# A change to a kernel

A Trainium2 kernel in Tile. Each change is traced through the code before it is run; then its result is given, and at the end why.

## The inputs

From the reference program:

~~~python
D_MODEL = 1024
BATCH = 1
SEQ = 256
DEPTH = 2
PLE_DIM = 256
D_FF = 2816
EPS = 1e-6
ROPE_THETA = 500000.0
ROPE_FRACTION = 4
NEG_BIG = -1e30
A_HEAD_DIM = 64
A_HEADS_PER_GROUP = 4
A_GROUPS = ((128, 1), (512, 4), (2048, 16))
A_HEADS = A_HEADS_PER_GROUP * len(A_GROUPS)
A_WIDTH = A_HEADS * A_HEAD_DIM
A_OUT = A_HEADS_PER_GROUP * A_HEAD_DIM
B_HEADS = 8
B_DK = 128
B_DV = 96
B_QK_WIDTH = B_HEADS * B_DK
B_WIDTH = B_HEADS * B_DV
B_CHUNK = 32
C_HEADS = 6
C_NOPE = 128
C_ROPE = 64
C_V = 128
C_Q_RANK = 384
C_KV_RANK = 256
C_ROPE_THETA = 10000.0
C_WIDTH = C_HEADS * C_V
C_QBLOCK = 128
N_BRANCHES = 3
IN_SIZES = (A_WIDTH, A_WIDTH, A_WIDTH, B_QK_WIDTH, B_QK_WIDTH, B_WIDTH, B_WIDTH, C_Q_RANK, C_KV_RANK, C_ROPE, N_BRANCHES * D_MODEL)
IN_WIDTH = sum(IN_SIZES)
kernel_name = 'hybrid_gated_parallel_mixer_trunk'
F32 = jnp.float32
_drawn_inputs = setup_inputs
def setup_inputs(seed: int = 0) -> dict:
    key = jax.random.key(seed)
    ks = jax.random.split(key, 32)
    L = DEPTH
    D = D_MODEL
    def w(k, shape, fan_in):
        return jax.random.normal(k, shape, F32) * fan_in ** -0.5
    def gain(k, shape):
        return 1.0 + 0.05 * jax.random.normal(k, shape, F32)
    return {
        'x': jax.random.normal(ks[0], (BATCH, SEQ, D), F32),
        'p': jax.random.normal(ks[1], (DEPTH, BATCH, SEQ, PLE_DIM), F32),
        'norm_ffn1': gain(ks[2], (L, D)),
        'w_ffn1_up': w(ks[3], (L, D, 2 * D_FF), D),
        'w_ffn1_down': w(ks[4], (L, D_FF, D), D_FF),
        'norm_mix': gain(ks[5], (L, D)),
        'w_in': w(ks[6], (L, D, IN_WIDTH), D),
        'b_lb_logits': 0.1 * jax.random.normal(ks[7], (L, B_QK_WIDTH), F32),
        'b_gnorm': gain(ks[8], (L, B_DV)),
        'c_q_norm': gain(ks[9], (L, C_Q_RANK)),
        'w_c_qb': w(ks[10], (L, C_Q_RANK, C_HEADS * (C_NOPE + C_ROPE)), C_Q_RANK),
        'c_kv_norm': gain(ks[11], (L, C_KV_RANK)),
        'w_c_kvb': w(ks[12], (L, C_KV_RANK, C_HEADS * (C_NOPE + C_V)), C_KV_RANK),
        'w_branch_a': w(ks[13], (L, A_OUT, D), A_OUT),
        'w_branch_b': w(ks[14], (L, B_WIDTH, D), B_WIDTH),
        'w_branch_c': w(ks[15], (L, C_WIDTH, D), C_WIDTH),
        'w_out': w(ks[16], (L, D, D), D),
        'norm_ffn2': gain(ks[17], (L, D)),
        'w_ffn2_up': w(ks[18], (L, D, 2 * D_FF), D),
        'w_ffn2_down': w(ks[19], (L, D_FF, D), D_FF),
        'norm_ple': gain(ks[20], (L, D)),
        'w_ple_gate': w(ks[21], (L, D, D), D),
        'w_ple_proj': w(ks[22], (L, PLE_DIM, D), PLE_DIM),
        'norm_final': gain(ks[23], (D,)),
    }
def setup_inputs(seed=0):
    import zlib
    import numpy as np
    out = dict(_drawn_inputs(seed))
    spreads = {}
    factors = {'b_gnorm': 2.72,
     'c_q_norm': 8.0,
     'c_kv_norm': 5.975,
     'norm_ple': 4.914,
     'b_lb_logits': 3.3}
    for name, (base, spread) in spreads.items():
        noise = np.random.default_rng([zlib.crc32(name.encode()), seed]).standard_normal(out[name].shape)
        drawn = base * np.exp(spread * noise) if base else spread * noise
        out[name] = jnp.asarray(drawn.astype(out[name].dtype))
    for name, factor in factors.items():
        out[name] = (out[name] * factor).astype(out[name].dtype)
    return out
~~~

## The kernel

This version passes the check below. Parts that the changes do not touch are left out, as marked.

~~~python
import numpy as np
import concourse.bacc as bacc
import concourse.bass as bass
import concourse.tile as tile
from concourse import mybir
from concourse.bass_utils import run_bass_kernel_spmd
F32 = mybir.dt.float32
F32R = mybir.dt.float32r
BF16 = mybir.dt.bfloat16
I32 = mybir.dt.int32
AF = mybir.ActivationFunctionType
OP = mybir.AluOpType
AX = mybir.AxisListType
DM, SEQ, DEPTH, DFF, PLE = 1024, 256, 2, 2816, 256
# ... lines 15 to 17 left out
FB = DFF // 256
OFF_AQ, OFF_BQ, OFF_BF, OFF_BI, OFF_BG, OFF_CQ, OFF_CKV, OFF_GATE = 0, 2304, 3328, 4352, 5120, 5888, 6272, 6592
A_SCALE = 64 ** -0.5
C_SCALE = 192 ** -0.5
INPUTS = ["x", "p", "norm_ffn1", "w_ffn1_up", "w_ffn1_down", "norm_mix", "w_in", "b_lb_logits", "b_gnorm",
          "c_q_norm", "w_c_qb", "c_kv_norm", "w_c_kvb", "w_branch_a", "w_branch_b", "w_branch_c", "w_out",
# ... lines 24 to 31 left out
def shape_consts():
# ... lines 33 to 40 left out
    mask_c = np.where(np.concatenate([d > -999, d >= 0], 1), f(0), f(NEG)).astype(f)
    reset = np.broadcast_to((np.arange(512) % 32 != 0).astype(f), (128, 512))
    cf = np.concatenate([np.eye(128, dtype=f), mask_a, mask_c, reset, rope_consts(16, 500000.0),
                         rope_consts(64, 10000.0)], 1)
# ... lines 45 to 50 stand in the diff
class Build:
    def __init__(self, nc, tc, a, pools):
        self.nc, self.tc, self.a = nc, tc, a
        self.__dict__.update(pools)
    def unit(self, ap, k, n):
        nc = self.nc
        m = k * n
        raw = self.wraw.tile([128, 1024], F32, name="raw")
        nc.sync.dma_start(raw[:, :m].rearrange("p (k n) -> p k n", k=k), ap)
        return self.split_unit(raw, k, n)
    def split_unit(self, raw, k, n):
        nc = self.nc
# ... lines 63 to 70 stand in the diff
    def mm3(self, out, ah, al, bh, bl, start, stop):
        mm = self.nc.tensor.matmul
        mm(out, ah, bh, start=start, stop=False)
        mm(out, ah, bl, start=False, stop=False)
        mm(out, al, bh, start=False, stop=stop)
    def hl(self, h, l, src, gain=None):
        nc = self.nc
        if gain is None:
            nc.scalar.copy(h, src)
            nc.vector.tensor_tensor(l, src, h.bitcast(F32), op=OP.subtract)
        else:
            nc.scalar.activation(h, src, AF.Copy, scale=gain)
            nc.vector.scalar_tensor_tensor(l, src, gain, h.bitcast(F32), op0=OP.mult, op1=OP.subtract)
    def rsqrt(self, out, ss, n, cols):
        nc = self.nc
        ms = self.small.tile([128, cols], F32, name="ms", tag="ms")
        nc.vector.tensor_scalar(ms, ss, 1.0 / n, EPS, op0=OP.mult, op1=OP.add)
        nc.gpsimd.tensor_tensor(out, ms, self.mhalf[:, :cols], op=OP.pow)
    def new_xt(self):
        self.xth = [self.act.tile([128, 8, 128], F32R, name=f"xth{t}", tag=f"xth{t}") for t in range(2)]
        self.xtl = [self.act.tile([128, 8, 128], F32R, name=f"xtl{t}", tag=f"xtl{t}") for t in range(2)]
    def to_xt(self, src, t, half, gcol):
        nc = self.nc
        pt = self.pt.tile([128, 4, 128], F32, name="pt")
        for k in range(4):
            nc.tensor.transpose(pt[:, k, :], src[:, half * 512 + k * 128:half * 512 + (k + 1) * 128], self.ident)
        s = slice(half * 4, half * 4 + 4)
        if gcol is None:
            self.hl(self.xth[t][:, s, :], self.xtl[t][:, s, :], pt)
        else:
            for k in range(4):
                kk = half * 4 + k
                self.hl(self.xth[t][:, kk, :], self.xtl[t][:, kk, :], pt[:, k, :],
                        gain=self.gains[:, gcol + kk:gcol + kk + 1])
    def norm_begin(self, gcol):
        self.gcol = gcol
        if gcol is not None:
# ... lines 108 to 113 stand in the diff
        if self.gcol is not None:
            self.to_xt(self.x[:, t, :], t, half, self.gcol)
        jk = self.tm.tile([128, 512], F32, name="jk", tag="tm")
        nc.scalar.activation(jk, xs, AF.Square, accum_out=self.ss[t][:, half:half + 1])
    def norm_finish(self, t):
        nc = self.nc
        s1 = self.small.tile([128, 1], F32, name="s1", tag="s1")
        nc.vector.tensor_tensor(s1, self.ss[t][:, 0:1], self.ss[t][:, 1:2], op=OP.add)
        self.rsqrt(self.rstd[t], s1, DM, 1)
    def xmm(self, out, t, k, rh, rl, start, stop):
        self.mm3(out, self.xth[t][:, k, :], self.xtl[t][:, k, :], rh, rl, start, stop)
    def ffn(self, wup, wdown, gcol_next, mid=None):
# ... lines 126 to 132 stand in the diff
                    acc[t, half] = self.acc.tile([128, 512], F32, name="acc", tag="acc")
                for f in range(2):
# ... lines 135 to 140 stand in the diff
            for q in range(4):
                raw = self.wraw.tile([128, 1024], F32, name="raw")
                r4 = raw.rearrange("p (k s c) -> p k s c", k=2, s=2)
                for s in range(2):
                    nc.sync.dma_start(r4[:, :, s, :], self.rows(wup, q * 256, 2, s * DFF + b * 256, 256))
                us.append(self.split_unit(raw, 2, 512))
            def up(q, t):
# ... lines 148 to 195 stand in the diff
        nc = self.nc
        pin = self.tm.tile([128, 2, 256], F32, name="pin", tag="tm")
        nc.scalar.dma_start(pin, self.a["p"][i].rearrange("(t p) c -> p t c", p=128))
        pt = self.pt.tile([128, 2, 256], F32, name="pt")
        for t in range(2):
            for k in range(2):
                nc.tensor.transpose(pt[:, k, t * 128:(t + 1) * 128], pin[:, t, k * 128:(k + 1) * 128], self.ident)
        hh = self.fh.tile([128, 2, 256], F32R, name="fh")
        ll = self.fl.tile([128, 2, 256], F32R, name="fl")
        self.hl(hh, ll, pt)
        self.pp = self.act.tile([128, 2, 1024], F32, name="pp", tag="merged")
        for half in range(2):
            u = self.unit(self.rows(self.a["w_ple_proj"][i], 0, 2, half * 512, 512), 2, 512)
            for t in range(2):
                ps = self.pu.tile([128, 512], F32, name="pu")
                for k in range(2):
                    self.mm3(ps, hh[:, k, t * 128:(t + 1) * 128], ll[:, k, t * 128:(t + 1) * 128],
                             u.h[:, k, :], u.l[:, k, :], k == 0, k == 1)
                nc.scalar.copy(self.pp[:, t, half * 512:(half + 1) * 512], ps)
# ... lines 215 to 234 stand in the diff
        for t in range(2):
            for q in range(4):
                for k in range(2):
                    self.xmm(pu[t][:, :n], t, q * 2 + k, us[q].h[:, k, :], us[q].l[:, k, :],
                             q == 0 and k == 0, q == 3 and k == 1)
            evac(t, pu[t][:, :n])
    def tmt(self, name):
        return self.tm.tile([128, 512], F32, name=name, tag="tm")
    def rope(self, v, heads, cs, t, r):
# ... lines 244 to 248 left out
        b = self.tmt("rb")[:, :heads * r].rearrange("p (h r) -> p h r", h=heads)
        nc.vector.tensor_tensor(b[:, :, 0:h], v[:, :, h:r], sn, op=OP.mult)
        nc.vector.tensor_tensor(b[:, :, h:r], v[:, :, 0:h], sp, op=OP.mult)
        nc.vector.tensor_tensor(v[:, :, 0:r], v[:, :, 0:r], cos, op=OP.mult)
        nc.vector.tensor_tensor(v[:, :, 0:r], v[:, :, 0:r], b, op=OP.add)
    def softmax_part(self, P, ps, mask, m, init):
        self.nc.vector.tensor_tensor_reduce(P, ps, mask, 1.0, init, OP.add, OP.max, m)
    def branch_a_in(self, w):
        nc = self.nc
        rstd = self.rstd
        self.aqk = self.ar1.tile([128, 12, 256], F32, name="aqk", tag="ar1a")
        self.av = self.ar1.tile([128, 2, 768], F32, name="av", tag="ar1b")
        def qk(j):
            def f(t, ps):
                tt = self.tmt("aq")
                nc.scalar.activation(tt, ps, AF.Copy, scale=rstd[t])
                self.rope(tt.rearrange("p (h d) -> p h d", h=8), 8, self.rope_a, t, 16)
                pt = self.pt.tile([128, 4, 128], F32, name="pt")
                for k in range(4):
                    nc.tensor.transpose(pt[:, k, :], tt[:, k * 128:(k + 1) * 128], self.ident)
                nc.scalar.copy(self.aqk[:, 4 * j:4 * j + 4, t * 128:(t + 1) * 128], pt)
            return f
        def vv(c0, n):
            def f(t, ps):
                nc.scalar.activation(self.av[:, t, c0:c0 + n], ps, AF.Copy, scale=rstd[t])
# ... lines 274 to 281 stand in the diff
        ya = self.tm.tile([128, 2, 256], F32, name="ya", tag="tm")
        for j in range(4):
            po = self.acc.tile([128, 2, 64], F32, name="po", tag="acc")
            st = self.small.tile([128, 8], F32, name="sta", tag="sta")
            PTs = []
            for n, (qt, kb) in enumerate(((0, 0), (1, 0), (1, 1))):
                ps = self.acc.tile([128, 3, 128], F32, name="psa", tag="acc")
                for g in range(3):
                    h = 4 * g + j
                    r = slice((h % 2) * 64, (h % 2) * 64 + 64)
                    mm(ps[:, g, :], self.aqk[r, h // 2, qt * 128:(qt + 1) * 128],
                       self.aqk[r, 6 + h // 2, kb * 128:(kb + 1) * 128], start=True, stop=True)
                P = self.pp_.tile([128, 384], F32, name="P", tag="P", bufs=3)
                init = NEG if n < 2 else st[:, 1:2]
                self.softmax_part(P, ps.rearrange("p g k -> p (g k)"), self.mask_a[:, 0 if qt == kb else 1, :],
                                  st[:, n:n + 1], init)
                PTs.append(P)
            nc.vector.tensor_scalar(st[:, 3:6], st[:, 0:3], -A_SCALE, None, op0=OP.mult)
            sm = self.small.tile([128, 6], F32, name="sma", tag="sma")
            for n in range(3):
                P = PTs[n]
                b = 3 if n == 0 else 5
                nc.scalar.activation(P, P, AF.Exp, bias=st[:, b:b + 1], scale=A_SCALE, accum_out=sm[:, n:n + 1])
            nc.vector.tensor_tensor(sm[:, 1:2], sm[:, 1:2], sm[:, 2:3], op=OP.add)
            nc.vector.reciprocal(sm[:, 3:5], sm[:, 0:2])
            for n, (qt, kb) in enumerate(((0, 0), (1, 0), (1, 1))):
                pt = self.pt.tile([128, 3, 128], F32, name="pt")
                for g in range(3):
                    nc.tensor.transpose(pt[:, g, :], PTs[n][:, g * 128:(g + 1) * 128], self.ident)
                PT = self.pp_.tile([128, 3, 128], F32, name="PT", tag="PT", bufs=2)
                if n == 1:
                    nc.vector.tensor_copy(PT, pt)
                else:
                    nc.scalar.copy(PT, pt)
                for g in range(3):
                    h = 4 * g + j
                    mm(po[:, qt, :], PT[:, g, :], self.av[:, kb, h * 64:(h + 1) * 64],
                       start=(g == 0 and n < 2), stop=(g == 2 and n != 1))
# ... lines 320 to 325 stand in the diff
                nc.tensor.transpose(pt[:, k, t * 128:(t + 1) * 128], ya[:, t, k * 128:(k + 1) * 128], self.ident)
# ... lines 327 to 346 stand in the diff
                nc.scalar.activation(vB[:, t, :], ps, AF.Copy, scale=rstd[t])
            def ev_g(t, ps):
                nc.scalar.activation(sgB[:, t, :], ps, AF.Silu, scale=rstd[t])
# ... lines 350 to 370 stand in the diff
                for hh in range(2):
                    c = 8 * i + h0 + hh
                    nc.vector.tensor_scalar(lf[:, hh, :], lf[:, hh, :], self.oml[:, c:c + 1], self.lb[:, c:c + 1],
                                            op0=OP.mult, op1=OP.add)
                nc.scalar.activation(lf, lf, AF.Ln)
                cum = lf.rearrange("p h l -> p (h l)")
                nc.vector.tensor_tensor_scan(cum, self.reset, cum, 0.0, OP.mult, OP.add)
                cv = cum.rearrange("p (c l) -> p c l", l=32)
                def e_tile(nm):
                    return self.ar2.tile([128, 512], F32, name=nm, tag=nm)
                e1, e2, e4 = e_tile("e1"), e_tile("e2"), e_tile("e4")
                e3 = cum
                nc.vector.tensor_tensor(e1.rearrange("p (c l) -> p c l", l=32), cv,
                                        cv[:, :, 15:16].to_broadcast([128, 16, 32]), op=OP.subtract)
                nc.vector.tensor_tensor(e4.rearrange("p (c l) -> p c l", l=32),
                                        cv[:, :, 31:32].to_broadcast([128, 16, 32]), cv, op=OP.subtract)
                nc.scalar.activation(e2, e1, AF.Exp, scale=-1.0)
# ... lines 388 to 392 left out
                for hh in range(2):
                    c = 8 * i + h0 + hh
                    s = slice(hh * 256, (hh + 1) * 256)
                    for e in (e2, e4):
                        nc.vector.scalar_tensor_tensor(e[:, s], sgn[pr][:, hh, :], self.oml[:, c:c + 1], e[:, s],
                                                       op0=OP.mult, op1=OP.mult)
                pt = self.pt.tile([128, 512], F32, name="pt")
                for hh in range(2):
                    for t in range(2):
                        nc.tensor.transpose(pt[:, (hh * 2 + t) * 128:(hh * 2 + t + 1) * 128],
                                            qt[t][:, (2 * pr + hh) * 128:(2 * pr + hh + 1) * 128], self.ident)
# ... lines 404 to 408 left out
                at = self.at[pr]
                nc.vector.copy_predicated(at, self.mask_b[:, None, :].to_broadcast([128, 4, 128]), pa)
                pt = self.pt.tile([128, 4, 128], F32, name="pt")
# ... lines 412 to 423 left out
                S = [self.ar2.tile([128, 7, 96], F32, name="S", tag="S", bufs=2) for hh in range(2)]
                for cc in range(7):
                    t, c = divmod(cc, 4)
                    for hh in range(2):
                        u = pU[c][:, hh * 2 + t, :]
                        if cc == 0:
                            nc.scalar.copy(S[hh][:, 0, :], u)
                        else:
                            nc.vector.scalar_tensor_tensor(S[hh][:, cc, :], S[hh][:, cc - 1, :],
                                                           ends[:, hh * 8 + cc:hh * 8 + cc + 1], u,
                                                           op0=OP.mult, op1=OP.add)
                po = self.acc.tile([128, 2, 2, 96], F32, name="pob", tag="acc")
                mm(po.rearrange("p t h d -> p (t h d)"), self.zero[:, 0:128], self.zero, start=True, stop=False,
                   skip_group_check=True)
                for hh in range(2):
                    vc = (2 * pr + hh) * 96
                    for t in range(2):
                        mm(po[:, t, hh, :], at[:, hh * 2 + t, :], vB[:, t, vc:vc + 96], start=False, stop=False,
                           skip_group_check=True)
                    for cc in range(1, 8):
                        t, c = divmod(cc, 4)
                        mm(po[32 * c:32 * c + 32, t, hh, :], e3[:, hh * 256 + cc * 32:hh * 256 + cc * 32 + 32],
                           S[hh][:, cc - 1, :], start=False, stop=(hh == 1 and cc == 7), skip_group_check=True,
                           tile_position=(0, 32 * c))
                sq = self.tmt("sq")
                nc.scalar.activation(sq[:, :384], po.rearrange("p t h d -> p (t h d)"), AF.Square)
                s4 = self.small.tile([128, 4], F32, name="s4", tag="s4")
                nc.vector.tensor_reduce(s4, sq[:, :384].rearrange("p (a d) -> p a d", d=96), axis=AX.X, op=OP.add)
                r4 = self.small.tile([128, 4], F32, name="r4", tag="r4")
                self.rsqrt(r4, s4, 96, 4)
                yv = ybt[:, :, pr * 192:(pr + 1) * 192].rearrange("p t (h d) -> p t h d", h=2)
                nc.vector.tensor_tensor(yv, po, r4.rearrange("p (t h) -> p t h", t=2).unsqueeze(3)
# ... lines 456 to 461 stand in the diff
                    yb.append((self.fh.tile([128, 2, 256], F32R, name="fh"),
                               self.fl.tile([128, 2, 256], F32R, name="fl")))
                pt = self.pt.tile([128, 256], F32, name="pt")
# ... lines 465 to 474 stand in the diff
        qh = [qha[:, 0, :], qha[:, 1, :], qhb[:, 0, :]]
        ql = [qla[:, 0, :], qla[:, 1, :], qlb[:, 0, :]]
        vh = [vh[:, 0, :], vh[:, 1, :]]
        vl = [vl[:, 0, :], vl[:, 1, :]]
        kpeT = self.ar1.tile([128, 256], F32, name="kpeT", tag="kpeT")
        gq, gk = self.g_cq + 3 * i, self.g_ckv + 2 * i
        def norm_t(src, n, gc, dh, dl, t):
            jk = self.tmt("jk")
# ... lines 483 to 486 left out
            nc.vector.tensor_scalar(src, src, r, None, op0=OP.mult)
            pt = self.pt.tile([128, 4, 128], F32, name="pt")
            for k in range(n // 128):
                nc.tensor.transpose(pt[:, k, :], src[:, k * 128:(k + 1) * 128], self.ident)
            for k in range(n // 128):
                s = slice(t * 128, (t + 1) * 128)
                self.hl(dh[k][:, s], dl[k][:, s], pt[:, k, :], gain=self.gains[:, gc + k:gc + k + 1])
        def ev_q(t, ps):
            tt = self.tmt("cq")
            nc.scalar.activation(tt[:, :384], ps, AF.Copy, scale=rstd[t])
            norm_t(tt[:, :384], 384, gq, qh, ql, t)
        def ev_kv(t, ps):
            tt = self.tmt("ckv")
            nc.scalar.activation(tt[:, :320], ps, AF.Copy, scale=rstd[t])
            self.rope(tt[:, 256:320].unsqueeze(1), 1, self.rope_c, t, 64)
            nc.vector.tensor_copy(tt[:, 320:384], tt[:, 256:320])
            pt = self.pt.tile([128, 128], F32, name="pt")
# ... lines 504 to 511 stand in the diff
        knT = self.ar1.tile([128, 6, 256], F32, name="knT", tag="ar1b")
        qpe = [self.tmt("qpe") for t in range(2)]
        for hd in range(6):
            u = self.unit(self.rows(self.a["w_c_qb"][i], 0, 3, hd * 192, 192), 3, 192)
            pu = self.pu.tile([128, 512], F32, name="pu")
            for k in range(3):
                self.mm3(pu[:, 0:256], u.h[:, k, 0:128], u.l[:, k, 0:128], qh[k], ql[k], k == 0, k == 2)
            for t in range(2):
                s = slice(t * 128, (t + 1) * 128)
                for k in range(3):
                    self.mm3(pu[:, 256 + t * 64:320 + t * 64], qh[k][:, s], ql[k][:, s],
                             u.h[:, k, 128:192], u.l[:, k, 128:192], k == 0, k == 2)
            nc.scalar.copy(qnT[:, hd, :], pu[:, 0:256])
            for t in range(2):
                nc.vector.tensor_copy(qpe[t][:, hd * 64:(hd + 1) * 64], pu[:, 256 + t * 64:320 + t * 64])
        qpeT = self.ar1.tile([128, 3, 256], F32, name="qpeT", tag="qpeT")
        for t in range(2):
            self.rope(qpe[t][:, :384].rearrange("p (h d) -> p h d", h=6), 6, self.rope_c, t, 64)
            pt = self.pt.tile([128, 3, 128], F32, name="pt")
# ... lines 531 to 536 stand in the diff
            ul = u.l.rearrange("p k (h s d) -> p k h s d", h=2, s=2)
            pu = self.pu.tile([128, 2, 256], F32, name="pu")
            for hh in range(2):
                for k in range(2):
                    self.mm3(pu[:, hh, :], uh[:, k, hh, 0, :], ul[:, k, hh, 0, :], vh[k], vl[k],
                             k == 0, k == 1)
            nc.scalar.copy(knT[:, 2 * h2:2 * h2 + 2, :], pu)
            pu = self.pu.tile([128, 2, 2, 128], F32, name="pu")
            for t in range(2):
                s = slice(t * 128, (t + 1) * 128)
# ... lines 547 to 553 stand in the diff
            P = self.pp_.tile([128, 384], F32, name="P", tag="P", bufs=3)
            st = self.small.tile([128, 8], F32, name="stc", tag="stc")
            for qt in range(2):
                o = ps[:, qt * 128:128 + qt * 256]
                mm(o, qnT[:, hd, qt * 128:(qt + 1) * 128], knT[:, hd, 0:128 * (qt + 1)], start=True, stop=False)
                mm(o, qpeT[r, hd // 2, qt * 128:(qt + 1) * 128], kpeT[r, 0:128 * (qt + 1)], start=False, stop=True)
                self.softmax_part(P[:, qt * 128:128 + qt * 256], o, self.mask_c[:, 128 - 128 * qt:256],
                                  st[:, qt:qt + 1], NEG)
            nc.vector.tensor_scalar(st[:, 2:4], st[:, 0:2], -C_SCALE, None, op0=OP.mult)
            for qt in range(2):
                s = slice(qt * 128, 128 + qt * 256)
                nc.scalar.activation(P[:, s], P[:, s], AF.Exp, bias=st[:, 2 + qt:3 + qt], scale=C_SCALE,
                                     accum_out=st[:, 4 + qt:5 + qt])
            nc.vector.reciprocal(st[:, 6:8], st[:, 4:6])
            for qt in range(2):
                s = slice(qt * 128, 128 + qt * 256)
                nc.vector.tensor_scalar(P[:, s], P[:, s], st[:, 6 + qt:7 + qt], None, op0=OP.mult)
            pt = self.pt.tile([128, 3, 128], F32, name="pt")
            for n in range(3):
                nc.tensor.transpose(pt[:, n, :], P[:, n * 128:(n + 1) * 128], self.ident)
            PT = self.pp_.tile([128, 3, 128], F32, name="PT", tag="PT", bufs=2)
            nc.scalar.copy(PT, pt)
            po = self.acc.tile([128, 256], F32, name="poc", tag="acc")
            mm(po, vC[:, 0, hd * 128:(hd + 1) * 128], PT[:, 0:2, :].rearrange("p a b -> p (a b)"),
               start=True, stop=False, skip_group_check=True)
            mm(po[:, 128:256], vC[:, 1, hd * 128:(hd + 1) * 128], PT[:, 2, :], start=False, stop=True,
               skip_group_check=True)
# ... lines 581 to 622 stand in the diff
                self.to_xt(self.merged[:, t, :], t, half, None)
# ... lines 624 to 635 stand in the diff
        nc.scalar.dma_start(cf, a["const_f"])
        o = 0
        def take(n):
# ... lines 639 to 641 left out
        self.ident = take(128)
        self.mask_a = take(768).rearrange("p (a k) -> p a k", a=2)
        self.mask_c = take(256)
        self.reset = take(512)
        self.rope_a = take(64).rearrange("p (t s d) -> p t s d", t=2, s=2)
# ... lines 647 to 653 stand in the diff
            n = a[name].shape[0] * a[name].shape[1] // 128
            nc.scalar.dma_start(g[r:r + n, :], a[name].rearrange("l (k p) -> (l k) p", p=128))
            cols[name] = r
            r += n
        pt = self.pt.tile([128, 128], F32, name="pt")
        nc.tensor.transpose(pt[:, :r], g[:r, :], self.ident[:r, :r])
        self.gains = self.const.tile([128, 128], F32, name="gains")
# ... lines 661 to 663 left out
        self.mhalf = self.const.tile([128, 4], F32, name="mhalf")
        nc.vector.memset(self.mhalf, -0.5)
        self.gnorm = self.const.tile([128, 2, 96], F32, name="gnorm")
        bg = a["b_gnorm"]
        nc.gpsimd.dma_start(self.gnorm, bass.AP(tensor=bg.tensor, offset=bg.offset, ap=[[0, 128], [96, 2], [1, 96]]))
        self.at = []
        for n in range(2):
            at = self.const.tile([128, 4, 128], F32, name=f"at{n}")
            nc.vector.memset(at, 0.0)
            self.at.append(at)
        self.zero = self.const.tile([128, 384], BF16, name="zero")
# ... lines 675 to 677 left out
        self.lb = self.const.tile([128, 16], F32, name="lb")
        self.oml = self.const.tile([128, 16], F32, name="oml")
        e = self.const.tile([128, 24], F32, name="lbe")
# ... lines 681 to 683 left out
        tt(e[:, 0:8], l0, m, op=OP.subtract)
        tt(e[:, 8:16], l1, m, op=OP.subtract)
# ... lines 686 to 725 left out
        for n, bufs in POOLS.items():
            pools[n] = es.enter_context(tc.tile_pool(name=n, bufs=bufs))
        for n, bufs in (("pu", 2), ("pt", 2), ("acc", 4)):
# ... lines 729 to 746 left out
~~~

## The check

Each version is built for the chip and then run in the instruction-level simulator with its race detector on. The run must end, and the outputs must be finite and agree with the reference within bounds. A version can fail by a data race, a semaphore race, a deadlock, NaN or inf, wrong values, a read of memory that it has not written, or a refusal by the build. The simulator fills memory that was never written with NaN and refuses most reads of bytes that still belong to an earlier tile. Tile gives a tile its slot at its first write; tiles of one tag take their slots in the order in which the code first writes them, while other ready work may be reordered; a deadlock over slots is found when the kernel is built. The race detector takes semaphore waits and drains, with what follows from them, as order. Queue order serves between TensorE's matmuls and transposes, except in the row-tile case below; on another engine it does not order a compute instruction's write after an earlier compute instruction's read, whatever the distance. It also counts as data races, when nothing orders them, two engines on one PSUM bank and 32-partition quadrant, reads included; two matmuls from different row tiles of one tiling mode into one bank and quadrant; and two Pool instructions in which different Q7 cores both read or both write the same 16 partitions, the cores being counted from each operand's start partition. A wait on an engine's compute instruction covers its earlier compute instructions. Most reads of SBUF or PSUM bytes last written under another tensor's name are refused, padding included.

## Change 1, to the kernel above

~~~diff
--- before.py
+++ after.py
@@ -45,6 +45,7 @@
     mask_b = ((i // 32 == j // 32) & (i <= j)).astype(np.int32)
     return np.ascontiguousarray(cf, dtype=f), np.ascontiguousarray(mask_b)
 CONST_W = 128 + 768 + 256 + 512 + 64 + 256
+SPLIT_AHEAD = 0
 class Unit:
     def __init__(self, h, l):
         self.h, self.l = h, l
@@ -63,8 +64,9 @@
         m = k * n
         h = self.wh.tile([128, 1024], F32R, name="h")
         l = self.wl.tile([128, 1024], F32R, name="l")
-        nc.scalar.copy(h[:, :m], raw[:, :m])
-        nc.vector.tensor_tensor(l[:, :m], raw[:, :m], h[:, :m].bitcast(F32), op=OP.subtract)
+        with self.tc.high_priority(offset=SPLIT_AHEAD):
+            nc.scalar.copy(h[:, :m], raw[:, :m])
+            nc.vector.tensor_tensor(l[:, :m], raw[:, :m], h[:, :m].bitcast(F32), op=OP.subtract)
         return Unit(h[:, :m].rearrange("p (k n) -> p k n", k=k), l[:, :m].rearrange("p (k n) -> p k n", k=k))
     def rows(self, w, r0, k, c0, n):
         return w[r0:r0 + 128 * k, c0:c0 + n].rearrange("(k p) n -> p k n", p=128)
@@ -108,6 +110,16 @@
             self.new_xt()
         self.ss = [self.small.tile([128, 2], F32, name="ss", tag="ss") for t in range(2)]
         self.rstd = [self.small.tile([128, 1], F32, name="rstd", tag="rstd") for t in range(2)]
+    def norm_begin_early(self, gcol):
+        self.next = gcol
+    def norm_after(self, t, half):
+        if half == 0:
+            return
+        if t == 0:
+            self.norm_begin(self.next)
+        for h in range(2):
+            self.norm_half(t, h)
+        self.norm_finish(t)
     def norm_half(self, t, half):
         nc = self.nc
         xs = self.x[:, t, half * 512:(half + 1) * 512]
@@ -126,7 +138,6 @@
         nc = self.nc
         rstd = self.rstd
         acc = {}
-        prev = []
         def down(b, d, hT, t, first, last):
             for half in range(2):
                 if first:
@@ -135,6 +146,24 @@
                     self.mm3(acc[t, half], hT[0][:, f, t * 128:(t + 1) * 128], hT[1][:, f, t * 128:(t + 1) * 128],
                              d[f].h[:, 0, half * 512:(half + 1) * 512], d[f].l[:, 0, half * 512:(half + 1) * 512],
                              first and f == 0, last and f == 1)
+        def down_units(b):
+            return [self.unit(self.rows(wdown, b * 256 + f * 128, 1, 0, 1024), 1, 1024) for f in range(2)]
+        def hid(pu, t):
+            sg = self.tm.tile([128, 256], F32, name="sg", tag="tm")
+            hd = self.tm.tile([128, 256], F32, name="hd", tag="tm")
+            nc.scalar.activation(sg, pu[t][:, 0, :], AF.Silu, scale=rstd[t])
+            nc.vector.scalar_tensor_tensor(hd, pu[t][:, 1, :], rstd[t], sg, op0=OP.mult, op1=OP.mult)
+            return hd
+        def hid_t(pt, hd, t):
+            for f in range(2):
+                nc.tensor.transpose(pt[:, f, t * 128:(t + 1) * 128], hd[:, f * 128:(f + 1) * 128], self.ident)
+        def finish(t):
+            for half in range(2):
+                xs = self.x[:, t, half * 512:(half + 1) * 512]
+                nc.vector.scalar_tensor_tensor(xs, acc[t, half], 0.5, xs, op0=OP.mult, op1=OP.add)
+                self.norm_half(t, half)
+            self.norm_finish(t)
+        prev = None
         for b in range(FB):
             pu = [self.pu.tile([128, 2, 256], F32, name="pu") for t in range(2)]
             us = []
@@ -148,48 +177,50 @@
                 for k in range(2):
                     self.xmm(pu[t].rearrange("p s c -> p (s c)"), t, q * 2 + k, us[q].h[:, k, :], us[q].l[:, k, :],
                              q == 0 and k == 0, q == 3 and k == 1)
-            if b == 0:
+            hh = self.fh.tile([128, 2, 256], F32R, name="fh")
+            ll = self.fl.tile([128, 2, 256], F32R, name="fl")
+            if b in (0, FB - 1):
                 order = [(q, t) for t in range(2) for q in range(4)]
             else:
                 order = [(q, t) for q in range(4) for t in range(2)]
             for q, t in order:
                 up(q, t)
-            d = [self.unit(self.rows(wdown, b * 256 + f * 128, 1, 0, 1024), 1, 1024) for f in range(2)]
-            pt = self.pt.tile([128, 2, 256], F32, name="pt")
-            for t in range(2):
-                sg = self.tm.tile([128, 256], F32, name="sg", tag="tm")
-                hd = self.tm.tile([128, 256], F32, name="hd", tag="tm")
-                nc.scalar.activation(sg, pu[t][:, 0, :], AF.Silu, scale=rstd[t])
-                nc.vector.scalar_tensor_tensor(hd, pu[t][:, 1, :], rstd[t], sg, op0=OP.mult, op1=OP.mult)
-                for f in range(2):
-                    nc.tensor.transpose(pt[:, f, t * 128:(t + 1) * 128], hd[:, f * 128:(f + 1) * 128], self.ident)
-            hh = self.fh.tile([128, 2, 256], F32R, name="fh")
-            ll = self.fl.tile([128, 2, 256], F32R, name="fl")
-            self.hl(hh, ll, pt)
-            prev.append((b, d, (hh, ll)))
-            if b < FB - 1 and len(prev) == 2:
-                pb, pd, ph = prev.pop(0)
+            hds = [hid(pu, t) for t in range(2)]
+            if b < FB - 1:
+                if prev is not None:
+                    d = down_units(b - 1)
+                    for t in range(2):
+                        down(b - 1, d, prev, t, b == 1, False)
+                pt = self.pt.tile([128, 2, 256], F32, name="pt")
                 for t in range(2):
-                    down(pb, pd, ph, t, pb == 0, False)
-        if mid is not None:
-            mid()
-        self.norm_begin(gcol_next)
-        for t in range(2):
-            for pb, pd, ph in prev:
-                down(pb, pd, ph, t, pb == 0, pb == FB - 1)
-            for half in range(2):
-                xs = self.x[:, t, half * 512:(half + 1) * 512]
-                nc.vector.scalar_tensor_tensor(xs, acc[t, half], 0.5, xs, op0=OP.mult, op1=OP.add)
-                self.norm_half(t, half)
-            self.norm_finish(t)
+                    hid_t(pt, hds[t], t)
+                self.hl(hh, ll, pt)
+            else:
+                d0 = down_units(b - 1)
+                if mid is not None:
+                    mid()
+                self.norm_begin(gcol_next)
+                d1 = None
+                for t in range(2):
+                    pt = self.pt.tile([128, 2, 128], F32, name="pt")
+                    for f in range(2):
+                        nc.tensor.transpose(pt[:, f, :], hds[t][:, f * 128:(f + 1) * 128], self.ident)
+                    self.hl(hh[:, :, t * 128:(t + 1) * 128], ll[:, :, t * 128:(t + 1) * 128], pt)
+                    down(b - 1, d0, prev, t, False, False)
+                    d1 = d1 or down_units(b)
+                    down(b, d1, (hh, ll), t, False, True)
+                    finish(t)
+            prev = (hh, ll)
     def square_linear(self, w, consume):
+        xh, xl = self.xth, self.xtl
         for half in range(2):
             us = [self.unit(self.rows(w, q * 256, 2, half * 512, 512), 2, 512) for q in range(4)]
             for t in range(2):
                 ps = self.acc.tile([128, 512], F32, name="sq", tag="acc")
                 for q in range(4):
                     for k in range(2):
-                        self.xmm(ps, t, q * 2 + k, us[q].h[:, k, :], us[q].l[:, k, :],
+                        kk = q * 2 + k
+                        self.mm3(ps, xh[t][:, kk, :], xl[t][:, kk, :], us[q].h[:, k, :], us[q].l[:, k, :],
                                  q == 0 and k == 0, q == 3 and k == 1)
                 consume(t, half, ps)
     def ple_proj(self, i):
@@ -215,20 +246,15 @@
     def ple(self, i, gcol_next):
         nc = self.nc
         rstd, pp = self.rstd, self.pp
-        xth, xtl = self.xth, self.xtl
-        todo = []
         def consume(t, half, ps):
             s = slice(half * 512, (half + 1) * 512)
             g = self.tm.tile([128, 512], F32, name="g", tag="tm")
             nc.scalar.activation(g, ps, AF.Sigmoid, scale=rstd[t])
             nc.vector.tensor_tensor(g, g, pp[:, t, s], op=OP.mult)
             nc.vector.tensor_tensor(self.x[:, t, s], self.x[:, t, s], g, op=OP.add)
+            self.norm_after(t, half)
+        self.norm_begin_early(gcol_next)
         self.square_linear(self.a["w_ple_gate"][i], consume)
-        self.norm_begin(gcol_next)
-        for t in range(2):
-            for half in range(2):
-                self.norm_half(t, half)
-            self.norm_finish(t)
     def proj(self, w, c0, n, evac):
         us = [self.unit(self.rows(w, q * 256, 2, c0, n), 2, n) for q in range(4)]
         pu = [self.pu.tile([128, 512], F32, name="pu") for t in range(2)]
@@ -274,8 +300,11 @@
             return f
         for j in range(3):
             self.proj(w, j * 512, 512, qk(j))
+            yield
         self.proj(w, 1536, 512, vv(0, 512))
+        yield
         self.proj(w, 2048, 256, vv(512, 256))
+        yield
     def branch_a(self):
         nc = self.nc
         mm = nc.tensor.matmul
@@ -320,6 +349,7 @@
             for qt in range(2):
                 nc.vector.tensor_scalar(ya[:, qt, j * 64:(j + 1) * 64], po[:, qt, :], sm[:, 3 + qt:4 + qt], None,
                                         op0=OP.mult)
+            yield
         pt = self.pt.tile([128, 2, 256], F32, name="pt")
         for t in range(2):
             for k in range(2):
@@ -327,20 +357,35 @@
         hh = self.fh.tile([128, 2, 256], F32R, name="fh")
         ll = self.fl.tile([128, 2, 256], F32R, name="fl")
         self.hl(hh, ll, pt)
-        return [(hh, ll)]
-    def branch_b(self, w, i):
-        nc = self.nc
-        mm = nc.tensor.matmul
+        self.ya = [(hh, ll)]
+        yield
+    def branch_b_in(self, w, i, hp):
+        nc = self.nc
         rstd = self.rstd
-        yb = []
-        for hp in range(2):
+        if True:
             ft, qt = {}, {}
             vB = self.ar2.tile([128, 2, 384], F32, name="vB", tag="vB")
             sgB = self.ar2.tile([128, 2, 384], F32, name="sgB", tag="sgB")
-            ybt = self.ar2.tile([128, 2, 384], F32, name="ybt", tag="ybt")
+            sig, sgn = {}, {}
+            self.bst = (qt, sig, sgn, vB, sgB)
+            def ev_f(t, ps):
+                ft[t] = self.tmt("bf")
+                nc.scalar.activation(ft[t], ps, AF.Copy, scale=rstd[t])
+                if t == 0:
+                    return
+                for pr in range(2):
+                    pt = self.pt.tile([128, 2, 256], F32, name="pt")
+                    for hh in range(2):
+                        for t in range(2):
+                            nc.tensor.transpose(pt[:, hh, t * 128:(t + 1) * 128],
+                                                ft[t][:, (2 * pr + hh) * 128:(2 * pr + hh + 1) * 128], self.ident)
+                    sig[pr] = self.ar2.tile([128, 2, 256], F32, name="sig", tag="sig", bufs=2)
+                    sgn[pr] = self.ar2.tile([128, 2, 256], F32, name="sgn", tag="sgn", bufs=2)
+                    nc.scalar.activation(sig[pr], pt, AF.Sigmoid)
+                    nc.scalar.activation(sgn[pr], pt, AF.Sigmoid, scale=-1.0)
             def keep(d, nm):
                 def f(t, ps):
-                    d[t] = self.tmt(nm)
+                    d[t] = self.ar2.tile([128, 512], F32, name=nm, tag=nm, bufs=2)
                     nc.scalar.activation(d[t], ps, AF.Copy, scale=rstd[t])
                 return f
             def ev_v(t, ps):
@@ -350,21 +395,23 @@
                 nc.gpsimd.tensor_tensor(sgB[:, t, :].rearrange("p (h d) -> p h d", h=4),
                                         sgB[:, t, :].rearrange("p (h d) -> p h d", h=4),
                                         self.gnorm[:, i, :].unsqueeze(1).to_broadcast([128, 4, 96]), op=OP.mult)
-            self.proj(w, OFF_BF + 512 * hp, 512, keep(ft, "bf"))
+            self.proj(w, OFF_BF + 512 * hp, 512, ev_f)
+            yield
+            self.proj(w, OFF_BG + 384 * hp, 384, ev_g)
+            yield
             self.proj(w, OFF_BQ + 512 * hp, 512, keep(qt, "bq"))
+            yield
             self.proj(w, OFF_BI + 384 * hp, 384, ev_v)
-            self.proj(w, OFF_BG + 384 * hp, 384, ev_g)
-            sig, sgn = {}, {}
-            for pr in range(2):
-                pt = self.pt.tile([128, 2, 256], F32, name="pt")
-                for hh in range(2):
-                    for t in range(2):
-                        nc.tensor.transpose(pt[:, hh, t * 128:(t + 1) * 128],
-                                            ft[t][:, (2 * pr + hh) * 128:(2 * pr + hh + 1) * 128], self.ident)
-                sig[pr] = self.ar2.tile([128, 2, 256], F32, name="sig", tag="sig", bufs=2)
-                sgn[pr] = self.ar2.tile([128, 2, 256], F32, name="sgn", tag="sgn", bufs=2)
-                nc.scalar.activation(sig[pr], pt, AF.Sigmoid)
-                nc.scalar.activation(sgn[pr], pt, AF.Sigmoid, scale=-1.0)
+            yield
+    def branch_b(self, i, hp):
+        nc = self.nc
+        mm = nc.tensor.matmul
+        if True:
+            qt, sig, sgn, vB, sgB = self.bst
+            ybt = self.ar2.tile([128, 2, 384], F32, name="ybt", tag="ybt")
+            if hp == 0:
+                self.yb = []
+            yb = self.yb
             for pr in range(2):
                 h0 = 4 * hp + 2 * pr
                 lf = sig[pr]
@@ -456,6 +503,7 @@
                                         .to_broadcast([128, 2, 2, 96]), op=OP.mult)
                 nc.vector.tensor_tensor(yv, yv, sgB[:, :, pr * 192:(pr + 1) * 192]
                                         .rearrange("p t (h d) -> p t h d", h=2), op=OP.mult)
+                yield
             for j in range(3):
                 f = 3 * hp + j
                 if f % 2 == 0:
@@ -465,10 +513,9 @@
                 for t in range(2):
                     nc.tensor.transpose(pt[:, t * 128:(t + 1) * 128], ybt[:, t, j * 128:(j + 1) * 128], self.ident)
                 self.hl(yb[-1][0][:, f % 2, :], yb[-1][1][:, f % 2, :], pt)
-        return yb
-    def branch_c(self, w, i):
-        nc = self.nc
-        mm = nc.tensor.matmul
+            yield
+    def branch_c_in(self, w, i):
+        nc = self.nc
         rstd = self.rstd
         vh, vl, qha, qla, qhb, qlb = [self.gt.tile([128, 2, 256], F32R, name=n, tag="gt")
                                       for n in ("ckh", "ckl", "cqh", "cql", "cqh2", "cql2")]
@@ -504,8 +551,10 @@
             nc.tensor.transpose(pt, tt[:, 256:384], self.ident)
             nc.scalar.copy(kpeT[:, t * 128:(t + 1) * 128], pt)
             norm_t(tt[:, :256], 256, gk, vh, vl, t)
+        self.proj(w, OFF_CQ, 384, ev_q)
+        yield
         self.proj(w, OFF_CKV, 320, ev_kv)
-        self.proj(w, OFF_CQ, 384, ev_q)
+        yield
         big = self.ar1.tile([128, 12, 256], F32, name="cbig", tag="ar1a")
         qnT = big[:, 0:6, :]
         vC = big[:, 6:12, :].rearrange("p (t a) b -> p t (a b)", t=2)
@@ -531,6 +580,7 @@
             for k in range(3):
                 nc.tensor.transpose(pt[:, k, :], qpe[t][:, k * 128:(k + 1) * 128], self.ident)
             nc.scalar.copy(qpeT[:, :, t * 128:(t + 1) * 128], pt)
+        yield
         for h2 in range(3):
             u = self.unit(self.rows(self.a["w_c_kvb"][i], 0, 2, h2 * 512, 512), 2, 512)
             uh = u.h.rearrange("p k (h s d) -> p k h s d", h=2, s=2)
@@ -547,7 +597,13 @@
                 for k in range(2):
                     self.mm3(pu[:, t], vh[k][:, s], vl[k][:, s], uh[:, k, :, 1, :], ul[:, k, :, 1, :], k == 0, k == 1)
             nc.vector.tensor_copy(vC[:, :, h2 * 256:(h2 + 1) * 256], pu.rearrange("p t h d -> p t (h d)"))
-        yc = []
+        self.cst = (qnT, knT, qpeT, kpeT, vC)
+        yield
+    def branch_c(self, i):
+        nc = self.nc
+        mm = nc.tensor.matmul
+        qnT, knT, qpeT, kpeT, vC = self.cst
+        yc = self.yc = []
         for hd in range(6):
             r = slice((hd % 2) * 64, (hd % 2) * 64 + 64)
             ps = self.acc.tile([128, 384], F32, name="psc", tag="acc")
@@ -581,42 +637,81 @@
             if hd % 2 == 0:
                 yc.append((self.fh.tile([128, 2, 256], F32R, name="fh"), self.fl.tile([128, 2, 256], F32R, name="fl")))
             self.hl(yc[-1][0][:, hd % 2, :], yc[-1][1][:, hd % 2, :], po)
-        return yc
-    def gated(self, i, br, y, wb):
+            yield
+    def gate(self, i, br, half):
         nc = self.nc
         rstd = self.rstd
+        gt = {}
+        def ev(t, ps):
+            gt[t] = self.gt.tile([128, 512], F32, name="gt", tag="gt")
+            nc.scalar.activation(gt[t], ps, AF.Sigmoid, scale=rstd[t])
+        self.proj(self.a["w_in"][i], OFF_GATE + br * 1024 + half * 512, 512, ev)
+        return gt
+    def gated(self, br, y, wb, half, gt):
+        nc = self.nc
+        us = [self.unit(self.rows(wb, q * 256, 2, half * 512, 512), 2, 512) for q in range(len(y))]
+        for t in range(2):
+            ps = self.pu.tile([128, 512], F32, name="pu")
+            for q, (yh, yl) in enumerate(y):
+                for k in range(2):
+                    s = slice(t * 128, (t + 1) * 128)
+                    self.mm3(ps, yh[:, k, s], yl[:, k, s], us[q].h[:, k, :], us[q].l[:, k, :],
+                             q == 0 and k == 0, q == len(y) - 1 and k == 1)
+            m = self.merged[:, t, half * 512:(half + 1) * 512]
+            if br == 0:
+                nc.vector.tensor_tensor(m, ps, gt[t], op=OP.mult)
+            else:
+                nc.vector.tensor_tensor(gt[t], ps, gt[t], op=OP.mult)
+                nc.vector.tensor_tensor(m, m, gt[t], op=OP.add)
+    def mixer(self, i, gcol_next):
+        nc = self.nc
         w = self.a["w_in"][i]
-        for half in range(2):
-            gt = {}
-            def ev(t, ps):
-                gt[t] = self.gt.tile([128, 512], F32, name="gt", tag="gt")
-                nc.scalar.activation(gt[t], ps, AF.Sigmoid, scale=rstd[t])
-            self.proj(w, OFF_GATE + br * 1024 + half * 512, 512, ev)
-            us = [self.unit(self.rows(wb, q * 256, 2, half * 512, 512), 2, 512) for q in range(len(y))]
-            for t in range(2):
-                ps = self.pu.tile([128, 512], F32, name="pu")
-                for q, (yh, yl) in enumerate(y):
-                    for k in range(2):
-                        s = slice(t * 128, (t + 1) * 128)
-                        self.mm3(ps, yh[:, k, s], yl[:, k, s], us[q].h[:, k, :], us[q].l[:, k, :],
-                                 q == 0 and k == 0, q == len(y) - 1 and k == 1)
-                m = self.merged[:, t, half * 512:(half + 1) * 512]
-                if br == 0:
-                    nc.vector.tensor_tensor(m, ps, gt[t], op=OP.mult)
-                else:
-                    nc.vector.tensor_tensor(gt[t], ps, gt[t], op=OP.mult)
-                    nc.vector.tensor_tensor(m, m, gt[t], op=OP.add)
-    def mixer(self, i, gcol_next):
-        nc = self.nc
-        w = self.a["w_in"][i]
-        self.branch_a_in(w)
-        ya = self.branch_a()
-        yb = self.branch_b(w, i)
-        yc = self.branch_c(w, i)
+        wa, wb, wc = self.a["w_branch_a"][i], self.a["w_branch_b"][i], self.a["w_branch_c"][i]
+        def run(g, n=1):
+            for _ in range(n):
+                next(g, None)
+        bi0, bi1 = self.branch_b_in(w, i, 0), self.branch_b_in(w, i, 1)
+        ai, at = self.branch_a_in(w), self.branch_a()
+        ci, ct = self.branch_c_in(w, i), self.branch_c(i)
+        run(bi0, 4)
+        b0 = self.branch_b(i, 0)
+        run(ai)
+        run(b0)
+        run(ai)
+        run(b0)
+        run(ai)
+        run(b0)
+        run(ai, 3)
+        run(ci, 2)
+        for _ in range(4):
+            run(bi1)
+            run(at)
+        b1 = self.branch_b(i, 1)
+        run(at)
         self.merged = self.act.tile([128, 2, 1024], F32, name="merged", tag="merged")
-        self.gated(i, 0, ya, self.a["w_branch_a"][i])
-        self.gated(i, 1, yb, self.a["w_branch_b"][i])
-        self.gated(i, 2, yc, self.a["w_branch_c"][i])
+        run(ci, 1)
+        run(b1)
+        run(ci, 1)
+        g = self.gate(i, 0, 0)
+        self.gated(0, self.ya, wa, 0, g)
+        run(b1)
+        g = self.gate(i, 0, 1)
+        self.gated(0, self.ya, wa, 1, g)
+        run(b1)
+        g = self.gate(i, 1, 0)
+        run(ct, 1)
+        self.gated(1, self.yb, wb, 0, g)
+        run(ct, 1)
+        g = self.gate(i, 1, 1)
+        run(ct, 1)
+        self.gated(1, self.yb, wb, 1, g)
+        run(ct, 1)
+        g0 = self.gate(i, 2, 0)
+        run(ct, 1)
+        g1 = self.gate(i, 2, 1)
+        run(ct, 2)
+        self.gated(2, self.yc, wc, 0, g0)
+        self.gated(2, self.yc, wc, 1, g1)
         self.new_xt()
         for half in range(2):
             for t in range(2):
@@ -624,12 +719,9 @@
         def consume(t, half, ps):
             xs = self.x[:, t, half * 512:(half + 1) * 512]
             nc.vector.tensor_tensor(xs, xs, ps, op=OP.add)
+            self.norm_after(t, half)
+        self.norm_begin_early(gcol_next)
         self.square_linear(self.a["w_out"][i], consume)
-        self.norm_begin(gcol_next)
-        for t in range(2):
-            for half in range(2):
-                self.norm_half(t, half)
-            self.norm_finish(t)
     def constants(self):
         nc, a = self.nc, self.a
         cf = self.const.tile([128, CONST_W], F32, name="cf")
@@ -647,7 +739,7 @@
         self.rope_c = take(256).rearrange("p (t s d) -> p t s d", t=2, s=2)
         self.mask_b = self.const.tile([128, 128], I32, name="mask_b")
         nc.gpsimd.dma_start(self.mask_b, a["const_i"])
-        g = self.const.tile([128, 128], F32, name="gin")
+        g = self.tmt("gin")[:, :128]
         r = 0
         cols = {}
         for name in ("norm_ffn1", "norm_mix", "norm_ffn2", "norm_ple", "b_lb_logits", "c_q_norm", "c_kv_norm"):
~~~

### Trace

**Step 1. The hunks.**
- `SPLIT_AHEAD = 0`; the two split instructions go under `tc.high_priority(offset=0)`. Touches `wh`, `wl`, `wraw`.
- `norm_begin_early`, `norm_after`: the next norm moves inside `consume`. Touches `ss`, `rstd`, `xth*`, `xtl*`.
- `ffn`: down units loaded one block later; the last block is done per `t`. Touches `acc`, `fh`, `fl`, `tm`, `pt`, `wh`, `wl`.
- `square_linear` captures `xh, xl`; `ple` uses `norm_after`.
- Branches A, B, C become generators; B and C split into input and body. `bq` moves from `tm` to `ar2` with two slots; the f-gate transposes move into `ev_f`; the CQ projection goes before CKV.
- `gated` splits into `gate` and `gated`; `mixer` interleaves everything.
- `gin` moves from `const` to a `tm` tile.

**Step 2. The split under priority.** Operands are unchanged: `h` is still written by `nc.scalar.copy`, then `l` reads `h`. Can the wrapper alter slot order? With an offset of 0 nothing is asked to move, and first writes within one tag stay in code order in any case. The dependencies remain traced. The inside of `high_priority` is not printed.

**Step 3. ffn, indices.** `FB = 11`.
- b=0: `prev is None`, no down; `hid_t`, `hl`, `prev` = block 0.
- b=1: `down(0, d, prev, t, b == 1, False)`, so first is True; the four `acc` tiles are made here and start is set at f=0.
- b=5: down(4), neither first nor last.
- b=9: down(8).
- b=10: `d0` = units of block 9, `down(9, ..., False, False)`, then `down(10, ..., False, True)`, with stop at f=1.

Every block 0 to 10 is added once for each t. The weight rows are `b * 256 + f * 128` with the matching b, and `prev` belongs to b-1.

**Step 4. ffn, last block.** For t=0, `pt` is [128,2,128] and `hh[:, :, 0:128]` is [128,2,128]: shapes agree. `down(b, d1, (hh, ll), 0, ...)` reads columns 0 to 127 of `hh` only, just written; t=1 reads 128 to 255 after its own `hl`. Does `d1 = d1 or down_units(b)` load twice? The list of two Units is truthy, so once.

Do weight slots suffice? At the worst point `d0` (2) and `d1` (2) are live; the two units of `mid` come between and die in `ple_proj`. In the code's order the passing code held both pending pairs (4) while `mid` took another unit, more than here, so the slots likely suffice.

In `tm`, `hd1` stays live while `pin` and `jk` are written. That is at most one held tile beside transient ones, where the old code kept two `bq` tiles through `sq`. No stall follows.

**Step 5. xth replacement.** `norm_begin` runs after all `up` calls, so `xmm` there saw the old tiles. `finish(0)` writes new `xth0` and needs the old one free: its last reader is `up(q, 0)`, earlier in code. The same holds for t=1.

In `square_linear`, `norm_after(0, 1)` calls `norm_begin`, which rebinds `self.xth` before (half=1, t=1) is issued. Would that matmul read the new tile? No: `xh, xl = self.xth, self.xtl` was taken at entry. Is there a slot cycle if the tag has one slot? New `xth0` waits for old `xth0`, whose last reader was (half 1, t 0), already issued. New `xth1` is written in `consume(1, 1)`, after old `xth1`'s last matmul. Tags differ per t, so there is no cycle.

**Step 6. rstd and x in ple.** `rstd` is captured. New `rstd[0]` is written after `consume(0,1)` has read old `rstd[0]`, while old `rstd[1]` is still wanted. With two slots the first free one is old `rstd[0]`'s; new `rstd[1]` follows old `rstd[1]`'s last read. `norm_half(0, 0)` reads x columns that `consume(0,0)` finished. `norm_after` skips half 0 and does both halves at half 1, so `ss` columns 0 and 1 are both written before `s1`.

**Step 7. Generator counts.**
- `bi0`: 4 yields, run 4.
- `ai`: 5 yields; runs 1+1+1+3 = 6, so finished.
- `b0`: 2+1 = 3 yields, run 3.
- `ci`: CQ, CKV, q heads, kv heads = 4 yields; runs 2+1+1.
- `bi1`: 4, run 4.
- `at`: 4+1 = 5; runs 4+1, and `self.ya` is set before the fifth yield.
- `b1`: run 3.
- `ct`: 6 yields; runs 1+1+1+1+1+2 = 7.

All bodies complete. Is `self.bst` overwritten too early? `bi1` first runs after `b0`'s third run, and `b0` unpacked its own tuple at its first. `b1` first runs after `bi1` set the new one.

**Step 8. ar1 and ar2 slots.** `cbig` shares `ar1a` with `aqk`, and `knT` shares `ar1b` with `av`. Their first writes are in `ci`'s third part, run after the fifth `at`, so all readers of `aqk` and `av` are issued. `kpeT` has its own tag and is written early. For hp=1, `sig`, `sgn`, `vB`, `sgB`, `bq` are first written after `b0` is done; `ybt` too. In `ev_f`, the inner `for t` rebinds the argument only after its use, and runs when both `ft` tiles exist. The moved names in `branch_b` are all unpacked; the left-out lines inside it cannot be checked.

**Step 9. gt, fh, tm, merged.** Six `gt` tiles are live through `ci` as before. The first `gate` comes after `ci`'s fourth part, whose matmuls are their last readers. Later at most four gate tiles live.

For `fh` the sequence is yb0, yb1 (b0), ya, yb2, yc0, yc1, yc2. For hp=1, f=3 goes to the second half of `yb[1]`, f=4 opens `yb[2]`: all halves are filled before `gated(1, ...)`, and `yc`'s six halves before `gated(2, ...)`. In the code's order the passing code kept seven live, more than here, so the slots likely suffice.

`ya` holds a `tm` slot over the later `bi1` parts, but only the first part uses `tm`, and that runs before `ya`. `merged` is first written in `gated(0, ...)`; the previous `pp` was last read in the earlier `ple`.

**Step 10. PSUM.** `pu` tiles of `proj` and `gated` are evacuated within one generator step, and `acc` tiles likewise; none is held over a yield. In branch A, h = 4g+j has constant parity over g, so one `psa` bank sees one row tile only. Across tiles, slot release puts an evacuation between them. The Trainium skill asks that two engines be kept apart by bank and quadrant; the tracked dependencies do that as traced.

**Step 11. gin and space.** Rows used: 64 + 16 + 6 + 4 = 90, and the transpose reads `g[:r, :]` only, all written by DMA into columns 0 to 127 of that tile. Nothing unwritten is read. Space: `bq` adds 2 x 2048 = 4096 bytes per partition, `gin` gives back 512, net 3584. `POOLS` is left out, so the total cannot be formed.

**Step 12. Weighing.** No data or slot fault appears. The riskiest new access is the early overwrite of `xth0` inside `square_linear`, closed by `xh, xl = self.xth, self.xtl` and the per-t tags. What remains open is SBUF space for `bq` (a build refusal) and, less, slot counts not printed. The forecast is a pass.

Verdict before the run: it passes the check (chance of passing: 83 in 100).

### Result

The version passed the check.

## Why change 1 passed

A near version deadlocked:

~~~text
DeadlockException: Deadlock detected!
Tile gt_3731 (needed by I-3732, InstActivation from kernel.py::647) is waiting for a slot of tag 'gt' (without tag= or offset=, a tile's tag is its name) of pool 'gt' (bufs=6); all of that tag's slots are held by ckh_3330, ckl_3331, cqh2_3334, cqh_3332, cql2_3335, cql_3333.
Tile pu_3765 (needed by I-3766, InstMatmult from kernel.py::75) is waiting for a slot of tag 'pu' (without tag= or offset=, a tile's tag is its name) of pool 'pu' (bufs=2); all of that tag's slots are held by pu_3705, pu_3706.
[cut]
~~~

From that version to this one:

~~~diff
--- before.py
+++ after.py
@@ -683,4 +683,5 @@
         run(b0)
         run(ai, 3)
+        run(ci, 2)
         for _ in range(4):
             run(bi1)
@@ -689,7 +690,7 @@
         run(at)
         self.merged = self.act.tile([128, 2, 1024], F32, name="merged", tag="merged")
-        run(ci)
+        run(ci, 1)
         run(b1)
-        run(ci)
+        run(ci, 1)
         g = self.gate(i, 0, 0)
         self.gated(0, self.ya, wa, 0, g)
@@ -698,5 +699,4 @@
         self.gated(0, self.ya, wa, 1, g)
         run(b1)
-        run(ci, 2)
         g = self.gate(i, 1, 0)
         run(ct, 1)
~~~

The place that could most easily have broken is the `gt` tag. `branch_c_in` writes six tiles there (`ckh`, `ckl`, `cqh`, `cql`, `cqh2`, `cql2`), and `gate` writes its own `gt` tiles under the same tag. The message gives `bufs=6`, so a gate tile must wait until one of the six is released, after its last readers: the q-head and kv-head matmuls in `ci`'s third and fourth parts.

This version runs `run(ci, 2)`, then `run(ci, 1)` twice, all before `g = self.gate(i, 0, 0)`, so those readers stand ahead of the first gate.

The near version ran only the CQ and CKV projections before that gate and left `run(ci, 2)`, the two reading parts, until after both branch 0 gates and their `gated` calls. Its message names an activation waiting for a `gt` slot held by exactly the six tiles. Both `pu` slots were held by `pu_3705` and `pu_3706`, likely the gate projection's results awaiting that activation. The late parts also need `pu`, and tiles of one tag get slots in the code's first-write order, so they could not go ahead. The rule is the check's statement on slots; the count is the message's.

On a chip. No chip run of this version is shown, and a pass in the simulator leaves that open.

The trace in hindsight. The deciding point is step 9: "The first `gate` comes after `ci`'s fourth part, whose matmuls are their last readers". Its clause on the last readers is exact only for `ckh` and `ckl`: the four `cq` tiles are last read in the third part, which also stands before the gate. That is the order the near version lacked. The trace did not know the six slots; the message supplies them.

Step 4 is false in "at most one held tile": `hds` holds `hd` for both t when `mid()` writes `pin`, so two are held there; only for `jk` of `finish(0)` is it one. Step 8 is false in "Their first writes are in `ci`'s third part" as to `knT`: it is first written in the `h2` loop, in the fourth part, still after the fifth `at`. The verdict stands.

Step 2 rests on an unprinted `high_priority`, step 6 on an assumed "With two slots" for `rstd`, and step 8 on left-out lines of `branch_b`. The pass settles the doubts of step 12: space for `bq`, and slot counts, suffice in the build.

To carry over. When a change interleaves stages that share a pool tag, count the tag's live tiles at each new first write and check that the last readers of the tiles to be replaced are issued earlier in the code, or else that they do not themselves wait for the waiting stage, as they do where those readers need a second tag that the waiting stage holds.
